# A change to a kernel

A Trainium2 kernel in raw Bass. Each change is traced through the code before it is run; then its result is given, and at the end why.

## The inputs

From the reference program:

~~~python
D_MODEL = 1024
BATCH = 1
SEQ = 256
DEPTH = 1
HEAD_DIM = 64
SB_HEADS = 8
MB_HEADS = 8
SB_WIDTH = SB_HEADS * HEAD_DIM
MB_WIDTH = MB_HEADS * HEAD_DIM
SB_QBLOCK = 128
MB_BLOCK = 256
MB_TOPK = 3
MB_QCHUNK = 64
REL_BUCKETS = 32
REL_MAX_DIST = 128
IN_WIDTH = 3 * SB_WIDTH + 3 * MB_WIDTH + 2 * D_MODEL
N_EXPERTS = 64
N_GROUPS = 8
TOPK_GROUPS = 4
TOPK_EXPERTS = 8
EXPERT_FF = 256
SHARED_FF = 256
ROUTED_SCALE = 2.5
MOE_ROW_BLOCK = 256
N_MOD = 6
EPS = 1e-6
NEG = -1e30
D_CONV = D_MODEL
CONV_WIDTH = 3
MLA_HEADS = 8
QK_NOPE = 128
QK_ROPE = 64
V_HEAD = 128
Q_LORA = 256
KV_LORA = 128
ROPE_THETA = 10000.0
Q_BLOCK = 128
MEM_LEN = 256
MEM_HEADS = 4
MEM_HEAD_DIM = D_MODEL // MEM_HEADS
N_EXPERTS_2 = 16
EXPERT_FF_2 = 1024
CAPACITY_FACTOR = 2
IN_COLS = 3 * D_CONV + Q_LORA + KV_LORA + QK_ROPE + 2 * D_MODEL
_drawn_inputs = setup_inputs
def setup_inputs(seed=0):
    out = dict(first_inputs(seed))
    for name, value in second_inputs(seed + 1).items():
        if name != "x":
            out[name + "_2"] = value
    return out
def setup_inputs(seed=0):
    import zlib
    import numpy as np
    out = dict(_drawn_inputs(seed))
    spreads = {}
    factors = {'norm_mix_g_2': 2.917,
     'conv_b_2': 4.249,
     'q_norm_g_2': 8.0,
     'kv_norm_g_2': 8.0,
     'b_gate_2': 8.0,
     'norm_mem_g_2': 8.0,
     'norm_memkv_g_2': 8.0,
     'norm_moe_g_2': 10.209,
     'norm_final_g_2': 8.031}
    for name, (base, spread) in spreads.items():
        noise = np.random.default_rng([zlib.crc32(name.encode()), seed]).standard_normal(out[name].shape)
        drawn = base * np.exp(spread * noise) if base else spread * noise
        out[name] = __import__('jax').numpy.asarray(drawn.astype(out[name].dtype))
    for name, factor in factors.items():
        out[name] = (out[name] * factor).astype(out[name].dtype)
    return out
~~~

## The kernel

This version passes the check below. Parts that the changes do not touch are left out, as marked.

~~~python
import math
from contextlib import ExitStack
import numpy as np
import concourse.bass as bass
from concourse import mybir
F32 = mybir.dt.float32
F32R = mybir.dt.float32r
I32 = mybir.dt.int32
ALU = mybir.AluOpType
ACT = mybir.ActivationFunctionType
AX = mybir.AxisListType.X
P = 128
D = 1024
KT = D // P
T = 256
TT = T // P
EPS = 1e-6
NEG = -1e30
HEADS = 8
# ... lines 20 to 29 left out
MLA_NOPE, MLA_ROPE, MLA_V = 128, 64, 128
QL, KVL = 256, 128
MEMH = 4
RING, SLOT = 6, 4096
BANKS = 7
PAD = 383
VEC = {}
for _name, _rows in (("c", 8), ("b_ada", 48), ("norm1_g", 8), ("norm2_g", 8), ("final_g", 8), ("norm_mix_g_2", 8),
                     ("norm_mem_g_2", 8), ("norm_memkv_g_2", 8), ("norm_moe_g_2", 8), ("norm_final_g_2", 8)):
    VEC[_name] = (sum(n for _, n in VEC.values()), _rows)
VEC2 = {}
for _name, _rows in (("b_gate_2", 16), ("conv_w_2", 24), ("conv_b_2", 8), ("q_norm_g_2", 2), ("kv_norm_g_2", 1),
                     ("rel_bias", 8)):
# ... lines 43 to 46 left out
def shape_tables():
# ... lines 48 to 50 left out
    before = (r[:, None] < r[None, :]).astype(np.float32)
# ... lines 52 to 58 left out
    half = MLA_ROPE // 2
# ... lines 60 to 72 left out
    bucket = np.where(n < 16, n, np.minimum(large, 31))
    onehot = (np.arange(32)[:, None] == bucket[None, :]).astype(np.float32)
# ... lines 75 to 85 stand in the diff
CHUNKS_B += [("w_in_2", _c, 512, 8) for _c in (1024, 1536, 2048, 2560, 3520, 4032, 4544, 5056)]
CHUNKS_B += [(_w, _c, 512, 8) for _w in ("w_conv_out_2", "w_mla_out_2", "w_mix_out_2", "w_mem_q_2", "w_mem_out_2")
# ... lines 88 to 95 left out
SLOT_A, NA = slots_of(CHUNKS_A, 0)
SLOT_B, NAB = slots_of(CHUNKS_B, NA)
NB = NAB - NA
SPLIT = [("a", n) for n, c in enumerate(CHUNKS_A) if c[0] not in WHOLE] + \
# ... lines 100 to 112 stand in the diff
        JOBS += [f"av{_s - 2}"]
JOBS += [f"br{_b}_{_j}" for _j in range(4) for _b in ("s", "m")] + [f"again{j}" for j in range(4)] + [f"out{j}" for j in range(4)] + ["ms2", "route1"]
# ... lines 115 to 118 left out
for _s in range(HEADS + 2):
# ... lines 120 to 129 left out
for _s in range(MEMH + 1):
    if _s < MEMH:
        JOBS += [f"mS{_s}"]
    if _s >= 1:
        JOBS += [f"mP{_s - 1}", f"mO{_s - 1}"]
# ... lines 135 to 143 stand in the diff
def build(nc, a, out):
    ctx = ExitStack()
    with ctx:
# ... lines 147 to 162 left out
        mod = sb("mod", [P, 48])
        items = sb("items", [P, 2, TT, ITEMS])
        small = sb("small", [P, 192])
# ... lines 166 to 173 left out
        def tiles(i, n=KT):
            return buf(i, n * T).rearrange("p (k t) -> p k t", t=T)
        ident = cst[:, C_ID:C_ID + P]
        before = cst[:, C_BEFORE:C_BEFORE + P]
        after = cst[:, C_AFTER:C_AFTER + P]
        ones = cst[:, C_ONES:C_ONES + P]
        mask3 = cst[:, C_BEFORE:C_BEFORE + 3 * P]
        iota = cst[:, C_IOTA:C_IOTA + P]
        xT, hT = tiles(0), tiles(1)
        QK = tiles(2, 16)
        V1 = buf(4).rearrange("p (t f) -> p t f", t=TT)
        G1 = tiles(5, 16)
        OT = tiles(7)
        merged = tiles(2)
        memK, memV = tiles(11), buf(12).rearrange("p (t f) -> p t f", t=TT)
        xN, memN = (buf(i).rearrange("p (t f) -> p t f", t=TT) for i in (4, 5))
        memT = tiles(10)
        sq = [tiles(8), tiles(9)]
        vec_rows = buf(6, 256, 0).rearrange("p (a c) -> p a c", a=2)
        csil = buf(6, 8, 256)
        cs32 = buf(6, 256, 512).rearrange("p (k c) -> p k c", k=KT)
        ada_rows = [buf(6, 512, 1024), buf(6, 512, 1536)]
        relb = buf(3, HEADS * P, 1024).rearrange("p (h c) -> p h c", h=HEADS)
# ... lines 197 to 209 left out
        def rstd_of(n):
            return buf(8, T, (n % 2) * T)
# ... lines 212 to 233 left out
        g_conv, g_mla = tiles(4), tiles(3)
# ... lines 235 to 262 left out
        def vcol(name, k):
            table, off = (VEC, 0) if name in VEC else (VEC2, P)
            return vec[:, off + table[name][0] + k:off + table[name][0] + k + 1]
        def vcols(name):
            table, off = (VEC, 0) if name in VEC else (VEC2, P)
            return vec[:, off + table[name][0]:off + table[name][0] + table[name][1]]
# ... lines 269 to 275 left out
        bank_full = [sem(f"bank{i}_full") for i in range(BANKS)]
        bank_free = [sem(f"bank{i}_free") for i in range(BANKS)]
        squares_ready, mean_ready, rstd_ready, normed = (sem(n) for n in ("squares_ready", "mean_ready", "rstd_ready", "normed"))
# ... lines 279 to 285 left out
        gates_exp, gates_ready = sem("gates_exp_ready"), sem("gates_ready")
# ... lines 287 to 298 left out
        acc_ready, acc_read = sem("accumulators_ready"), sem("accumulators_read")
# ... lines 300 to 306 left out
        def full(eng, name):
            eng.wait_ge(bank_full[AT[name][0]], AT[name][1] + 1)
            return bank(name)
        def evacuated(eng, name):
            eng.wait_ge(bank_free[AT[name][0]], AT[name][1] + 1)
        def frees(ins, name):
            ins.then_inc(bank_free[AT[name][0]], 1)
        def where(chunk_id):
            part, n = chunk_id
            chunks, at, base, loads = (CHUNKS_A, SLOT_A, 0, load_a) if part == "a" else (CHUNKS_B, SLOT_B, NA, load_b)
# ... lines 317 to 325 left out
        def _(sp):
            def load(ap, spec, done):
                name, c0, cols, k = spec
                if spec[:3] == ("w_in_2", 3072, 512):
                    dst = ap.rearrange("p (k c) -> p k c", k=k)
                    src = a[name][0].rearrange("(k p) c -> p k c", p=P)
# ... lines 332 to 381 left out
            with sp.Fori(0, TURNS2) as i:
                for c in range(24):
                    s = (NA + NB + c) % RING
                    sp.wait_ge(used_b, i * 24 + (NB + c - RING + 1))
                    if c < 16:
                        dst = ring[:, s, :].rearrange("p (g k) -> p g k", g=2)
                        for g, w in enumerate(("w_exp_gate_2", "w_exp_up_2")):
                            src = a[w][0, i * 4 + c // 4].rearrange("(p k) f -> p (k f)", p=P)
                            sp.dma_start(dst[:, g], src[:, (c % 4) * 2 * FF2:((c % 4) + 1) * 2 * FF2]).then_inc(load_b[s], 16)
# ... lines 391 to 395 left out
            for j in range(2):
                evacuated(sp, f"oN{2 * j + 1}")
                sp.dma_start(out[0, j * P:(j + 1) * P, :], buf(6, D, j * D)).then_inc(out_done, 16)
            sp.wait_ge(out_done, 32)
        def arrived(eng, chunk_id):
            _, done, value = where(chunk_id)
            eng.wait_ge(done, value)
        def arrived_moe1(eng, i, c):
            s = (NA + c) % RING
            base = sum(pieces(CHUNKS_A[m]) for m in range(len(CHUNKS_A)) if SLOT_A[m] % RING == s)
            eng.wait_ge(load_a[s], i * 32 + 16 * (base + 2))
        def arrived_moe2(eng, i, c):
            s = (NA + NB + c) % RING
            base = sum(pieces(CHUNKS_B[m]) for m in range(len(CHUNKS_B)) if SLOT_B[m] % RING == s)
            parts = [2] * 16 + [4] * 8
            mine = [m for m in range(24) if (NA + NB + m) % RING == s]
            eng.wait_ge(load_b[s], i * (16 * sum(parts[m] for m in mine)) + 16 * (base + sum(parts[m] for m in mine if m <= c)))
        @block.gpsimd
        def _(pool):
# ... lines 415 to 432 left out
        def _(act):
            A = nc.scalar.activation
            def copy_out(name, dst, src=None):
                src = full(act, name) if src is None else src
                frees(A(dst, src, ACT.Copy), name)
            turns_a = [None]
            def high(k, quarters=range(4)):
                if k >= len(SPLIT):
                    return
                for q in quarters:
                    if q == 0:
                        arrived(act, SPLIT[k])
                        part, n = SPLIT[k]
                        m = (SLOT_A if part == "a" else SLOT_B)[n] + 1
                        if part == "a":
                            if m >= RING:
                                act.wait_ge(used_a, m - RING + 1)
                        elif m - NA < RING:
                            act.wait_ge(used_a, turns_a[0] * 6 + (m - RING + 1))
                        else:
                            act.wait_ge(used_b, m - NA - RING + 1)
                    whole, _, hi = split_views(k, q)
                    A(hi, whole, ACT.Copy).then_inc(w_high, 1)
            def x_high_part(name, half):
                k = slice(4 * half, 4 * half + 4)
                A(PARTS[name][0][:, k, :], WHOLE_X[name][:, k, :], ACT.Copy).then_inc(x_high, 1)
# ... lines 459 to 463 left out
            for table, half in ((VEC, 0), (VEC2, 1)):
                for name, (r0, n) in table.items():
                    src = a[name]
                    if name == "rel_bias":
                        act.dma_start(vec_rows[r0:r0 + n, half, 0:32], src).then_inc(rows_in, 16)
                        continue
                    if name == "conv_w_2":
                        src = src[0].rearrange("w (k c) -> (w k) c", c=P)
                    elif len(src.shape) == 1:
                        src = src.rearrange("(k c) -> k c", c=P)
                    else:
                        src = src[0].rearrange("(k c) -> k c", c=P)
                    act.dma_start(vec_rows[r0:r0 + n, half, :], src).then_inc(rows_in, 16)
            evacuated(act, "vec")
            A(csil, vcols("c"), ACT.Silu).then_inc(csil_ready, 1)
# ... lines 479 to 481 left out
            def rms_act(n):
                act.wait_ge(mean_ready, n + 1)
                A(rstd_of(n), rstd_of(n), ACT.Ln).then_inc(act_step, 1)
                act.wait_ge(act_step, n + 1)
                A(rstd_of(n), rstd_of(n), ACT.Exp, scale=-0.5).then_inc(rstd_ready, 1)
# ... lines 487 to 489 left out
            high(0)
            def ada_copy(n):
# ... lines 492 to 500 stand in the diff
                    if g < 2:
# ... lines 502 to 505 left out
            for h in range(HEADS):
# ... lines 507 to 509 left out
                act.sem_inc(bias_staged, 1)
            normed_high("h1", 1)
            for c in range(6):
                high(5 + c)
                for j in range(2):
                    nm = f"in{c}_{j}"
                    if c in (0, 1, 3, 4):
                        m = 4 * (c - (c > 2)) + 2 * j
                        if m < 12:
                            act.wait_ge(bias_out, 16)
# ... lines 520 to 529 stand in the diff
                    A(sc_L, ps[:, 0:W3], ACT.Abs, scale=HD ** -0.5).then_inc(sb_abs, 1)
                    act.wait_ge(sb_abs, 3 * s + 1)
                    A(sc_L, sc_L, ACT.Exp, scale=-1.0).then_inc(sb_abs, 1)
                    act.wait_ge(sb_abs, 3 * s + 2)
                    act.wait_ge(cst_in, 48)
                    A(sc_L, sc_L, ACT.Ln, bias=ones[:, 0:1]).then_inc(sb_abs, 1)
                    act.wait_ge(at_max, s + 1)
                    A(sc_p[s % 2][:, 0:P], sc_p[s % 2][:, 0:P], ACT.Exp, bias=mx1[:, s % 2, 0:1],
# ... lines 538 to 546 stand in the diff
                    A(sc_a[h % 2], sc_a[h % 2], ACT.Exp).then_inc(sb_exp, 1)
# ... lines 548 to 554 left out
            evacuated(act, "av6")
# ... lines 556 to 565 stand in the diff
                    high(16)
# ... lines 567 to 571 left out
            for k in range(KT):
                if k % 4 == 0:
                    act.wait_ge(normed, 4 + k // 4 + 1)
                A(hT[:, k, :], hT[:, k, :], ACT.Identity, bias=mod[:, 24 + k:25 + k]).then_inc(act_func, 1)
            act.wait_ge(route_ready, 1)
            A(rt[:, 0:P], rt[:, 0:P], ACT.Exp, scale=-1.0).then_inc(act_func, 1)
            for j in range(4):
# ... lines 579 to 583 left out
                A(dst, full(act, nm).rearrange("p (c k) -> p c k", k=KT), ACT.Copy).then_inc(hn_high, 1)
# ... lines 585 to 589 left out
            with act.Fori(0, turns1) as i:
                for j in range(PAIRS_PER_TURN):
                    act.wait_ge(used_a, i * 6 + (NA + 3 * j + 2))
                    A(gu_s, psum[:, 5, :], ACT.Copy).then_inc(gu_copied, 1)
                    act.wait_ge(turned, i * 2 + (j + 1))
                    act.wait_ge(aT_ready, i * 2 + (j + 1))
                    A(sil1, psum[:, 6, 0:256], ACT.Silu).then_inc(sil_ready, 1)
                    act.wait_ge(pT_copied, i * 2 + (j + 1))
                    act.wait_ge(y0_done, i * 2 + (j + 1))
                    A(y_hi[:, 0:512], psum[:, 4, :], ACT.Copy, scale=wslot[:, j:j + 1]).then_inc(y_high0, 1)
                    act.wait_ge(used_a, i * 6 + (NA + 3 * j + 3))
                    A(y_hi[:, 512:D], psum[:, 7, :], ACT.Copy, scale=wslot[:, j:j + 1]).then_inc(y_high1, 1)
            rms_act(3)
            kb = SPLIT_AT[("b", 0)]
# ... lines 604 to 613 left out
            A(rstd_lo, rstd_lo, ACT.Ln).then_inc(act_func, 1)
            act.wait_ge(act_func, 10)
            A(rstd_lo, rstd_lo, ACT.Exp, scale=-0.5).then_inc(act_func, 1)
# ... lines 617 to 629 left out
            for s in range(HEADS + 2):
                if s < HEADS:
                    act.wait_ge(at_max, HEADS + s + 1)
                    for t in range(TT):
                        ins = A(at_p[s % 2][:, t * T:(t + 1) * T], bank(f"ls{s}")[:, t * T:(t + 1) * T], ACT.Exp,
                                bias=mx2[:, s % 2, t:t + 1], scale=(MLA_NOPE + MLA_ROPE) ** -0.5,
                                accum_out=sm2[:, s % 2, t:t + 1])
                    frees(ins, f"ls{s}")
                def fill(n):
# ... lines 639 to 641 left out
                    elif n >= 8:
                        ps = full(act, nm)
                        for t in range(2):
                            m = 2 * (n - 8) + t
# ... lines 646 to 653 stand in the diff
                    fill(2 * s)
# ... lines 655 to 661 left out
            x_high_part("conv", 0)
# ... lines 663 to 671 stand in the diff
            x_high_part("yn", 0)
            high(kb + 15)
# ... lines 674 to 683 left out
            for s in range(MEMH + 1):
                if s < MEMH:
                    act.wait_ge(at_max, 2 * HEADS + s + 1)
                    for t in range(TT):
                        ins = A(at_p[s % 2][:, t * T:(t + 1) * T], bank(f"mS{s}")[:, t * T:(t + 1) * T], ACT.Exp,
                                bias=mx2[:, s % 2, t:t + 1], scale=T ** -0.5, accum_out=sm2[:, s % 2, t:t + 1])
# ... lines 690 to 708 left out
            act.sem_inc(y20_copied, 1)
            with act.Fori(0, TURNS2) as i:
                for e in range(4):
                    act.wait_ge(used_b, i * 24 + (NB + 4 * e + 4))
                    A(gu_s, psum[:, 5 + 2 * (e % 2), :], ACT.Copy).then_inc(gu2_copied, 1)
# ... lines 714 to 719 left out
                A(y_s[:, 0:512], psum[:, 5, :], ACT.Copy).then_inc(y20_copied, 1)
            rms_act(7)
        @block.vector
        def _(dve):
            V = nc.vector
            steps = [0]
            def step(ins):
                ins.then_inc(dve_step, 1)
                steps[0] += 1
                return steps[0]
            def after_step(n=None):
                dve.wait_ge(dve_step, steps[0] if n is None else n)
            def low_part(k, quarters=range(4)):
                if k >= len(SPLIT):
                    return
                for q in quarters:
                    dve.wait_ge(w_high, 4 * k + q + 1)
                    whole, lo, hi = split_views(k, q)
                    V.tensor_tensor(lo, whole, hi.bitcast(F32), ALU.subtract).then_inc(w_low, 1)
# ... lines 739 to 752 left out
            for h in range(HEADS):
                ins = V.tensor_scalar(relb[0:32, h, :], ones[0:32, :], vcol("rel_bias", h)[0:32, :], None, ALU.mult)
# ... lines 755 to 764 stand in the diff
                frees(V.tensor_scalar(rstd_of(n), ps[:, 0:T], 1.0 / D, EPS, ALU.mult, ALU.add), name)
                evacuated(dve, name)
                dve.sem_inc(mean_ready, 1)
            def scaled(n, dst, src, gain, shift=None):
                dve.wait_ge(rstd_ready, n + 1)
# ... lines 770 to 775 left out
                if shift is not None:
                    after_step()
                    for k in range(KT):
                        ins = V.tensor_scalar(dst[:, k, :], dst[:, k, :], shift(k), None, ALU.add)
                        if k % 4 == 3:
# ... lines 781 to 790 stand in the diff
            x_low_part("mem", 0)
            x_low_part("mem", 1)
            low_part(0)
            NF = 4 * ADA_FIRST
            dve.wait_ge(mod_full, ADA_FIRST)
            V.tensor_tensor(mod[:, 0:NF], psum[:, 7, 0:NF], vcols("b_ada")[:, 0:NF], ALU.add).then_inc(mod_ready, 1)
            dve.wait_ge(mod_ready, 1)
            step(V.scalar_tensor_tensor(gs[:, 0:8], mod[:, 8:16], 1.0, vcols("norm1_g"), ALU.add, ALU.mult))
            after_step()
            low_part(1)
            scaled(1, hT, xT, lambda k: gs[:, k:k + 1], shift=lambda k: mod[:, k:k + 1])
            low_part(2)
            low_part(3)
            low_part(4)
            x_low_part("h1", 0)
            x_low_part("h1", 1)
            for c in range(6):
                low_part(5 + c)
# ... lines 809 to 814 stand in the diff
                    z = ps
# ... lines 816 to 835 left out
                if 1 <= s <= HEADS:
# ... lines 837 to 842 left out
                    dve.sem_inc(sb_arg, 1)
# ... lines 844 to 851 left out
                if 1 <= s <= HEADS:
# ... lines 853 to 869 stand in the diff
            after_step()
# ... lines 871 to 876 stand in the diff
                frees(V.tensor_tensor(G1[:, 8 + 2 * j:10 + 2 * j, :], ps, G1[:, 8 + 2 * j:10 + 2 * j, :], ALU.mult), f"brm_{j}")
                evacuated(dve, f"brs_{j}")
                evacuated(dve, f"brm_{j}")
                V.tensor_tensor(merged[:, 2 * j:2 * j + 2, :], merged[:, 2 * j:2 * j + 2, :], G1[:, 8 + 2 * j:10 + 2 * j, :],
                                ALU.add).then_inc(merged_ready, 1)
# ... lines 882 to 888 left out
            def residual(name, m0, gate):
                ps = full(dve, name)
                for t in range(2):
                    ins = V.scalar_tensor_tensor(xT[:, m0 + t, :], ps[:, t * T:(t + 1) * T], gate(m0 + t), xT[:, m0 + t, :],
                                                 ALU.mult, ALU.add)
# ... lines 894 to 902 stand in the diff
                t, half = j // 2, j % 2
                v = lambda ap: ap[:, t, :].rearrange("p (k c) -> p c k", k=KT)[:, 64 * half:64 * half + 64, :]
# ... lines 905 to 924 left out
            dve.sem_inc(route_ready, 1)
# ... lines 926 to 983 left out
            dve.sem_inc(route_ready, 1)
# ... lines 985 to 1002 left out
            dve.sem_inc(route_ready, 1)
# ... lines 1004 to 1020 left out
            dve.sem_inc(route_ready, 1)
# ... lines 1022 to 1055 left out
            def gather_copy(quarter, count):
                dve.wait_ge(gathered, count)
                V.tensor_copy(xg1[:, 2 * quarter:2 * quarter + 2, :],
                              psum[:, 4 + 3 * (quarter % 2), :].rearrange("p (k c) -> p k c", k=2)).then_inc(g_copied, 1)
            def transposed_copy(pair, count):
                dve.wait_ge(pT_done, count)
# ... lines 1062 to 1064 left out
            dve.sem_inc(aT_ready, 1)
# ... lines 1066 to 1070 left out
            with dve.Fori(0, turns1) as i:
                for j in range(PAIRS_PER_TURN):
# ... lines 1073 to 1084 left out
                    V.scalar_tensor_tensor(y_lo[:, 512:D], psum[:, 7, :], wslot[:, j:j + 1], y_hi32[:, 512:D], ALU.mult, ALU.subtract)\
                     .then_inc(y_copied, 1)
# ... lines 1087 to 1113 stand in the diff
            V.tensor_tensor(lsq, low[:, 0:3, :], low[:, 0:3, :], ALU.mult).then_inc(squares_ready, 1)
            low_part(kb + 2)
# ... lines 1116 to 1120 left out
            dve.sem_inc(q_scaled, 1)
# ... lines 1122 to 1128 left out
            for j in range(3):
                ps = full(dve, f"rot{j}")
                ms = (4 + 2 * j, 5 + 2 * j) if j < 2 else (3,)
# ... lines 1132 to 1142 left out
            def softmax_max(name, h, scale):
# ... lines 1144 to 1146 left out
                V.tensor_scalar(mx2[:, h % 2, :], mx2[:, h % 2, :], scale, None, ALU.mult).then_inc(at_max, 1)
# ... lines 1148 to 1174 left out
                        conv_tile(m)
                        conv_tile(m + 1)
# ... lines 1177 to 1193 stand in the diff
            low_part(kb + 14)
            for j in range(4):
# ... lines 1196 to 1200 left out
                V.tensor_tensor(yn[:, 2 * j:2 * j + 2, :], yn[:, 2 * j:2 * j + 2, :], g, ALU.add).then_inc(merged_ready, 1)
# ... lines 1202 to 1207 left out
            def plain_residual(name, m0):
                ps = full(dve, name).rearrange("p (k t) -> p k t", t=T)
# ... lines 1210 to 1218 stand in the diff
            x_low_part("h5", 1)
            low_part(kb + 18)
# ... lines 1221 to 1225 left out
            x_low_part("mo", 1)
# ... lines 1227 to 1235 stand in the diff
            V.tensor_reduce(mx2[:, 0, :], ps[:, 0:TT * E2].rearrange("p (t e) -> p t e", t=TT), AX, ALU.max,
# ... lines 1237 to 1258 left out
            dve.sem_inc(route_ready, 1)
# ... lines 1260 to 1267 left out
            for ahead in (g2_copied, aT2_ready, y21_copied):
                dve.sem_inc(ahead, 1)
            with dve.Fori(0, TURNS2) as i:
# ... lines 1271 to 1291 left out
                dve.wait_ge(used_b, i * 24 + (NB + 24))
# ... lines 1293 to 1301 stand in the diff
            for j in range(4):
# ... lines 1303 to 1305 left out
        def _(pe):
# ... lines 1307 to 1309 left out
            def start(name):
                opened.append(name)
                b, use = AT[name]
                if use:
                    pe.wait_ge(bank_free[b], use)
                return bank(name)
            def done(ins, name):
                ins.then_inc(bank_full[AT[name][0]], 1)
# ... lines 1318 to 1338 left out
            def project_whole(name, w, src, m):
                ps = start(name)
                nk = w.shape[1]
                for t in range(2):
                    for k in range(nk):
                        ins = mm(ps[:, t * T:(t + 1) * T], w[:, k, (m + t) * P:(m + t + 1) * P], src[:, k, :],
                                 start=(k == 0), stop=(k == nk - 1))
# ... lines 1346 to 1355 stand in the diff
                name, _, cols, k = (CHUNKS_A if part == "a" else CHUNKS_B)[n]
# ... lines 1357 to 1363 left out
            chunk_a = lambda n, cols=None: chunk("a", n)
            chunk_b = lambda n, cols=None: chunk("b", n)
            def used(sem_, slots=2):
                pe.sem_inc(sem_, slots)
# ... lines 1368 to 1386 left out
            def columns(n):
                evacuated(pe, f"ada{n}")
                for b in range(4):
                    m = 4 * n + b
                    ins = mm(psum[:, 7, m:m + 1], ada_rows[n % 2][:, b * P:(b + 1) * P], sel_col, start=True, stop=True)
                ins.then_inc(mod_full, 1)
            def modulation(n, place):
                w = chunk_a(place, 512)
                ps = start(f"ada{n}")
                for k in range(2):
                    for q in range(4):
                        ins = mm(ps[32 * q:32 * q + 32, :], cs32[:, 2 * q + k, :], w[:, 2 * q + k, :],
                                 start=(k == 0), stop=(k == 1))
                done(ins, f"ada{n}")
                full(pe, f"ada{n}")
                used(used_a, 1)
                if n == ADA_FIRST:
# ... lines 1404 to 1419 stand in the diff
            pe.wait_ge(relb_ready, 1)
# ... lines 1421 to 1424 left out
            for c in range(6):
                w = chunk_a(IN_A[c], 512)
                for j in range(2):
                    if c in (2, 5):
                        project_rows(f"in{c}_{j}", w, ("h1", 0), j)
                    else:
# ... lines 1431 to 1439 stand in the diff
            for s in range(HEADS + 2):
                if s < HEADS:
# ... lines 1442 to 1451 left out
                    if s % 2 == 0:
                        w_g = chunk_a(IN_A[c], 512)
                    project(f"in{c}_{s % 2}", w_g, ("h1", 0), 2 * (s % 2))
# ... lines 1455 to 1460 stand in the diff
                    ps = start(f"skip{h}")
# ... lines 1462 to 1466 left out
                    p = sc_p[h % 2]
# ... lines 1468 to 1473 stand in the diff
                    pe.wait_ge(sb_a, h + 1)
# ... lines 1475 to 1495 left out
            for j in range(4):
                if j % 2 == 0:
                    w = chunk_a(n0 + 12 + j // 2)
                project(f"out{j}", w, ("merged", 0), 2 * (j % 2))
                if j % 2:
                    full(pe, f"out{j}")
                    used(used_a)
            mean_square(2, sq[1])
            pe.wait_ge(wr1_in, 16)
            pe.wait_ge(act_func, KT)
            ps = start("route1")
            for t in range(TT):
                for k in range(KT):
# ... lines 1509 to 1597 left out
            with pe.Fori(0, turns1) as i:
                for j in range(PAIRS_PER_TURN):
# ... lines 1600 to 1617 left out
                    for b in range(4):
                        src = gu_s[:, 256 * (b // 2) + b % 2:256 * (b // 2) + 256:2]
# ... lines 1620 to 1641 left out
                        ins.then_inc(used_a if half else y0_done, 1)
# ... lines 1643 to 1651 stand in the diff
            full(pe, "ckv")
            used(used_b)
            for c in range(2):
                w = chunk_b(1 + c, 512)
                for j in range(2):
                    project(f"xc{2 * c + j}", w, ("h4", 0), 2 * j)
# ... lines 1658 to 1664 stand in the diff
                    done(mm(ps[:, T:2 * T], ones, lsq[:, 2, :], start=True, stop=True), "msq")
# ... lines 1666 to 1715 left out
            def fill(n):
# ... lines 1717 to 1796 left out
            for j in range(4):
# ... lines 1798 to 1801 left out
                if j % 2:
                    full(pe, f"mo{j}")
                    used(used_b)
            assert n == len(CHUNKS_B)
            mean_square(6, sq[1])
            pe.wait_ge(wr2_in, 16)
            pe.wait_ge(normed, 14)
            ps = start("route2")
            for t in range(TT):
# ... lines 1811 to 1849 left out
            pe.sem_inc(pwT2_done, 1)
            pe.sem_inc(scattered2, 1)
            for m in range(0, KT, 2):
                mm(psum[:, m // 2, :], zeros, cst[:, 0:512], start=True, stop=False, skip_group_check=True)
            with pe.Fori(0, TURNS2) as i:
# ... lines 1855 to 1894 left out
                pe.wait_ge(y20_copied, i + 2)
# ... lines 1896 to 1902 stand in the diff
                ps = start(f"oN{j}")
# ... lines 1904 to 1924 left out
~~~

## The check

Each version is built for the chip and then run in the instruction-level simulator with its race detector on. The run must end, and the outputs must be finite and agree with the reference within bounds. A version can fail by a data race, a semaphore race, a deadlock, NaN or inf, wrong values, a read of memory that it has not written, or a refusal by the build. The simulator fills memory that was never written with NaN and refuses most reads of bytes that still belong to an earlier tile.

## Change 1, to the kernel above

~~~diff
--- before.py
+++ after.py
@@ -75,11 +75,12 @@
     return {"cst": cst, "rope": rope, "buckets": onehot}
 ADA_FIRST, ADA = 4, 12
 IN_A = {}
-CHUNKS_A = [("w_ada", 512 * _j, 512, 8) for _j in range(ADA_FIRST)] + [("w_mem_kv_2", 512 * _j, 512, 8) for _j in range(4)]
+START = "kaakaakk"
+CHUNKS_A = [("w_ada" if _x == "a" else "w_mem_kv_2", 512 * START[:_i].count(_x), 512, 8) for _i, _x in enumerate(START)]
 for _c in range(10):
     IN_A[_c] = len(CHUNKS_A)
     CHUNKS_A += [("w_in", 512 * _c, 512, 8)]
-    CHUNKS_A += [("w_ada", 512 * _j, 512, 8) for _j in range(ADA_FIRST + 2 * _c, min(ADA_FIRST + 2 * _c + 2, ADA))]
+    CHUNKS_A += [("w_ada", 512 * _j, 512, 8) for _j in range(ADA_FIRST + _c, min(ADA_FIRST + _c + 1, ADA))]
 CHUNKS_A += [("w_branch_sb", 0, 1024, 4), ("w_branch_mb", 0, 1024, 4), ("w_out", 0, 512, 8), ("w_out", 512, 512, 8),
              ("shared_gu", 0, 0, 0), ("w_down_sh", 0, 1024, 2)]
 CHUNKS_B = [("w_in_2", 3072, 512, 8), ("w_in_2", 0, 512, 8), ("w_in_2", 512, 512, 8), ("w_uq_2", 0, 1536, 2), ("w_ukv_2", 0, 2048, 1)]
@@ -100,13 +101,15 @@
         [("b", n) for n, c in enumerate(CHUNKS_B) if c[0] not in WHOLE]
 SPLIT_AT = {x: k for k, x in enumerate(SPLIT)}
 JOBS = ["vec"] + [f"memT{j}" for j in range(4)] + [f"xT{j}" for j in range(4)] + ["ms0", "ms1"]
-JOBS += [f"ada{_j}" for _j in range(ADA_FIRST)] + [f"memkv{_g}_{_j}" for _g in range(4) for _j in range(2)]
+for _i, _x in enumerate(START):
+    _n = START[:_i].count(_x)
+    JOBS += [f"ada{_n}"] if _x == "a" else [f"memkv{_n}_{_j}" for _j in range(2)]
 JOBS += [f"rel{h}" for h in range(HEADS)]
 for _c in range(6):
-    JOBS += [f"in{_c}_{_j}" for _j in range(2)] + [f"ada{_j}" for _j in range(ADA_FIRST + 2 * _c, min(ADA_FIRST + 2 * _c + 2, ADA))]
+    JOBS += [f"in{_c}_{_j}" for _j in range(2)] + [f"ada{_j}" for _j in range(ADA_FIRST + _c, min(ADA_FIRST + _c + 1, ADA))]
 for _s in range(HEADS + 2):
     if _s < HEADS:
-        JOBS += [f"z{_s}", f"s{_s}", f"in{6 + _s // 2}_{_s % 2}"]
+        JOBS += [f"z{_s}", f"s{_s}", f"in{6 + _s // 2}_{_s % 2}"] + ([f"ada{ADA_FIRST + 6 + _s // 2}"] if _s in (1, 3) else [])
     if 1 <= _s <= HEADS:
         JOBS += [f"skip{_s - 1}", f"pT{_s - 1}"]
     if _s >= 2:
@@ -135,9 +138,12 @@
 JOBS += [f"mo{j}" for j in range(4)] + ["ms6", "route2"] + [f"gN{j}" for j in range(4)]
 JOBS += ["affT", "selT", "rank2"]
 JOBS2 = ["ms7"] + [f"oN{j}" for j in range(4)]
-AT = {name: (n % BANKS, n // BANKS) for n, name in enumerate(JOBS)}
-for _n, _name in enumerate(JOBS2):
-    AT[_name] = ((len(JOBS) + _n) % BANKS, (len(JOBS) + _n) // BANKS)
+AT, _next = {}, 0
+for _name in JOBS + JOBS2:
+    if _name == "ms3" and _next % BANKS == 3:
+        _next += 1
+    AT[_name] = (_next % BANKS, sum(b == _next % BANKS for b, _ in AT.values()))
+    _next += 1
 assert len(AT) == len(JOBS) + len(JOBS2)
 def last_uses(names):
     return list({AT[n][0]: n for n in names}.values())
@@ -492,9 +498,11 @@
                 if n >= 2:
                     act.wait_ge(mod_full, n - 1)
                 copy_out(f"ada{n}", ada_rows[n % 2])
-            for n in range(ADA_FIRST):
-                ada_copy(n)
-            for g in range(4):
+            for i, x in enumerate(START):
+                g = START[:i].count(x)
+                if x == "a":
+                    ada_copy(g)
+                    continue
                 high(g + 1)
                 for j in range(2):
                     nm = f"memkv{g}_{j}"
@@ -520,10 +528,10 @@
                         copy_out(nm, QK[:, m:m + 2, :], full(act, nm).rearrange("p (k t) -> p k t", t=T))
                     else:
                         copy_out(nm, V1[:, j, 512 * (c // 3):512 * (c // 3) + 512])
-                for n in range(ADA_FIRST + 2 * c, min(ADA_FIRST + 2 * c + 2, ADA)):
-                    ada_copy(n)
+                ada_copy(ADA_FIRST + c)
             for s in range(HEADS + 2):
                 if s < HEADS:
+                    high(11 + s // 2, (2 * (s % 2), 2 * (s % 2) + 1))
                     ps = full(act, f"z{s}")
                     if s >= 1:
                         act.wait_ge(sb_rest, s)
@@ -538,9 +546,10 @@
                       accum_out=sm1[:, s % 2, 0:1])
                     A(sc_p[s % 2][:, P:W3], sc_p[s % 2][:, P:W3], ACT.Exp, bias=mx1[:, s % 2, 1:2],
                       accum_out=sm1[:, s % 2, 1:2]).then_inc(at_exp, 1)
-                    high(11 + s // 2, (2 * (s % 2), 2 * (s % 2) + 1))
                     nm = f"in{6 + s // 2}_{s % 2}"
                     copy_out(nm, G1[:, 2 * s:2 * s + 2, :], full(act, nm).rearrange("p (k t) -> p k t", t=T))
+                    if s in (1, 3):
+                        ada_copy(ADA_FIRST + 6 + s // 2)
                 if 1 <= s <= HEADS:
                     h = s - 1
                     act.wait_ge(sb_arg, s)
@@ -556,10 +565,10 @@
             full(act, "pT7")
             x_high_part("O", 0)
             x_high_part("O", 1)
+            high(15)
             evacuated(act, "in9_1")
-            for q in range(4):
-                A(G1[:, 4 * q:4 * q + 4, :], G1[:, 4 * q:4 * q + 4, :], ACT.Exp, scale=-1.0).then_inc(gates_exp, 1)
-            high(15)
+            for q in (0, 2, 1, 3):
+                A(G1[:, 4 * q:4 * q + 4, :], G1[:, 4 * q:4 * q + 4, :], ACT.Sigmoid).then_inc(gates_ready, 1)
             for half in range(2):
                 act.wait_ge(merged_ready, 2 * half + 2)
                 if half == 0:
@@ -646,8 +655,7 @@
                             g, k = (g_conv, m) if m < 8 else (g_mla, m - 8)
                             if n == 8:
                                 act.wait_ge(conv_ready, KT)
-                            ins = A(g[:, k, :], ps[:, t * T:(t + 1) * T], ACT.Exp, scale=-1.0,
-                                    bias=small[:, 32 + m:33 + m])
+                            ins = A(g[:, k, :], ps[:, t * T:(t + 1) * T], ACT.Identity, bias=vcol("b_gate_2", m))
                         frees(ins, nm)
                 if s < HEADS:
                     high(kb + 4 + s, (0, 1))
@@ -663,9 +671,12 @@
             x_high_part("conv", 1)
             high(kb + 12)
             evacuated(act, "lo7")
-            full(act, "fill15")
+            evacuated(act, "fill15")
             x_high_part("mla", 0)
             x_high_part("mla", 1)
+            for g in (g_conv, g_mla):
+                for half in range(2):
+                    A(g[:, 4 * half:4 * half + 4, :], g[:, 4 * half:4 * half + 4, :], ACT.Sigmoid).then_inc(gates_ready, 1)
             high(kb + 13)
             high(kb + 14)
             act.wait_ge(merged_ready, 6)
@@ -755,10 +766,16 @@
             ins.then_inc(relb_ready, 1)
             for h in range(HEADS):
                 V.memset(bias_st[:, h, T:PAD], NEG).then_inc(bias_staged, 1)
-            step(V.tensor_scalar(small[:, 32:48], vcols("b_gate_2"), -1.0, None, ALU.mult))
-            def squares(n, src, sqb):
-                V.tensor_tensor(sqb[:, 0:4, :], src[:, 0:4, :], src[:, 0:4, :], ALU.mult).then_inc(squares_ready, 1)
-                V.tensor_tensor(sqb[:, 4:8, :], src[:, 4:8, :], src[:, 4:8, :], ALU.mult).then_inc(squares_ready, 1)
+            g_sq = small[:, 32:40]
+            step(V.tensor_tensor(g_sq, vcols("final_g"), vcols("final_g"), ALU.mult))
+            def squares(src, sqb, j, gain_sq=None):
+                if gain_sq is None:
+                    k = slice(2 * j, 2 * j + 2)
+                    V.tensor_tensor(sqb[:, k, :], src[:, k, :], src[:, k, :], ALU.mult).then_inc(squares_ready, 1)
+                    return
+                for k in (2 * j, 2 * j + 1):
+                    ins = V.scalar_tensor_tensor(sqb[:, k, :], src[:, k, :], gain_sq[:, k:k + 1], src[:, k, :], ALU.mult, ALU.mult)
+                ins.then_inc(squares_ready, 1)
             def mean(n):
                 name = f"ms{n}"
                 ps = full(dve, name)
@@ -781,10 +798,10 @@
                             ins.then_inc(normed, 1)
             for j in range(4):
                 evacuated(dve, f"memT{j}")
-            squares(0, memT, sq[0])
+                squares(memT, sq[0], j)
             for j in range(4):
                 evacuated(dve, f"xT{j}")
-            squares(1, xT, sq[1])
+                squares(xT, sq[1], j)
             mean(0)
             mean(1)
             scaled(0, memT, memT, lambda k: vcol("norm_memkv_g_2", k))
@@ -809,6 +826,7 @@
             for s in range(HEADS + 2):
                 if s < HEADS:
                     h = s
+                    low_part(11 + s // 2, (2 * (s % 2), 2 * (s % 2) + 1))
                     ps = full(dve, f"z{h}")
                     dve.wait_ge(sb_abs, 3 * h + 1)
                     step(V.tensor_scalar(sc_lb[h % 2], ps[:, 0:W3], HD ** -0.5, 0.0, ALU.mult, ALU.min))
@@ -853,17 +871,8 @@
                     h = s - 1
                     dve.wait_ge(sb_exp, h + 1)
                     V.tensor_tensor(sc_a[h % 2], sc_a[h % 2], mask3, ALU.mult).then_inc(sb_a, 1)
-                if s < HEADS:
-                    low_part(11 + s // 2, (2 * (s % 2), 2 * (s % 2) + 1))
             x_low_part("O", 0)
             x_low_part("O", 1)
-            for q in range(4):
-                dve.wait_ge(gates_exp, q + 1)
-                g = G1[:, 4 * q:4 * q + 4, :]
-                step(V.tensor_scalar(g, g, 1.0, None, ALU.add))
-                after_step()
-                step(V.reciprocal(g, g))
-            after_step()
             low_part(15)
             dve.wait_ge(mod_full, ADA)
             step(V.tensor_tensor(mod[:, NF:48], psum[:, 7, NF:48], vcols("b_ada")[:, NF:48], ALU.add))
@@ -871,6 +880,7 @@
             step(V.scalar_tensor_tensor(gs[:, 8:16], mod[:, 32:40], 1.0, vcols("norm2_g"), ALU.add, ALU.mult))
             after_step()
             for j in range(4):
+                dve.wait_ge(gates_ready, 2 + 2 * (j // 2))
                 ps = full(dve, f"brs_{j}").rearrange("p (k t) -> p k t", t=T)
                 frees(V.tensor_tensor(merged[:, 2 * j:2 * j + 2, :], ps, G1[:, 2 * j:2 * j + 2, :], ALU.mult), f"brs_{j}")
                 ps = full(dve, f"brm_{j}").rearrange("p (k t) -> p k t", t=T)
@@ -894,9 +904,8 @@
                 frees(ins, name)
             for j in range(4):
                 residual(f"out{j}", 2 * j, lambda m: mod[:, 16 + m:17 + m])
-            for j in range(4):
                 evacuated(dve, f"out{j}")
-            squares(2, xT, sq[1])
+                squares(xT, sq[1], j)
             mean(2)
             scaled(2, hT, xT, lambda k: gs[:, 8 + k:9 + k])
             def rows_low(j):
@@ -1087,27 +1096,38 @@
                     if j == 0:
                         onehots(i * 4 + 4)
             dve.wait_ge(scattered, turns1 * 2 + 1)
-            def add_accumulated(gate):
-                for m in range(KT):
+            def add_accumulated(j, gate):
+                for m in (2 * j, 2 * j + 1):
                     ps = psum[:, m // 2, (m % 2) * T:(m % 2) * T + T]
                     if gate is None:
                         ins = V.tensor_tensor(xT[:, m, :], ps, xT[:, m, :], ALU.add)
                     else:
                         ins = V.scalar_tensor_tensor(xT[:, m, :], ps, gate(m), xT[:, m, :], ALU.mult, ALU.add)
                 ins.then_inc(acc_read, 1)
-            add_accumulated(lambda m: mod[:, 40 + m:41 + m])
-            dve.wait_ge(acc_read, 1)
-            squares(3, xT, sq[1])
+            sq_g = tiles(7)
+            for j in range(4):
+                add_accumulated(j, lambda m: mod[:, 40 + m:41 + m])
+                dve.wait_ge(acc_read, j + 1)
+                squares(xT, sq[1], j)
+                squares(xT, sq_g, j, g_sq)
             mean(3)
+            dve.wait_ge(rstd_ready, 4)
+            r3, m4 = rstd_of(3), rstd_of(4)
+            ps = full(dve, "ms4")
+            step(V.scalar_tensor_tensor(m4, ps[:, 0:T], 1.0 / D, r3, ALU.mult, ALU.mult))
+            after_step()
+            step(V.tensor_tensor(m4, m4, r3, ALU.mult))
+            after_step()
+            frees(V.tensor_scalar(m4, m4, EPS, None, ALU.add), "ms4")
+            evacuated(dve, "ms4")
+            dve.sem_inc(mean_ready, 1)
             scaled(3, xT, xT, lambda k: vcol("final_g", k))
             dve.wait_ge(normed, 8)
-            squares(4, xT, sq[1])
             kb = SPLIT_AT[("b", 0)]
-            low_part(kb)
-            mean(4)
             scaled(4, hT, xT, lambda k: vcol("norm_mix_g_2", k))
             x_low_part("h4", 0)
             x_low_part("h4", 1)
+            low_part(kb)
             low_part(kb + 1)
             evacuated(dve, "cq")
             evacuated(dve, "ckv")
@@ -1177,17 +1197,10 @@
             x_low_part("conv", 0)
             x_low_part("conv", 1)
             low_part(kb + 12)
-            for q in range(4):
-                for n in range(2 * q, 2 * q + 2):
-                    evacuated(dve, f"fill{8 + n}")
-                g = (g_conv, g_mla)[q // 2][:, 4 * (q % 2):4 * (q % 2) + 4, :]
-                step(V.tensor_scalar(g, g, 1.0, None, ALU.add))
-                after_step()
-                step(V.reciprocal(g, g))
             x_low_part("mla", 0)
             x_low_part("mla", 1)
             low_part(kb + 13)
-            after_step()
+            dve.wait_ge(gates_ready, 8)
             for j in range(4):
                 ps = full(dve, f"conv{j}").rearrange("p (k t) -> p k t", t=T)
                 frees(V.tensor_tensor(yn[:, 2 * j:2 * j + 2, :], ps, g_conv[:, 2 * j:2 * j + 2, :], ALU.mult), f"conv{j}")
@@ -1210,9 +1223,8 @@
                 frees(V.tensor_tensor(xT[:, m0:m0 + 2, :], ps, xT[:, m0:m0 + 2, :], ALU.add), name)
             for j in range(4):
                 plain_residual(f"mix{j}", 2 * j)
-            for j in range(4):
                 evacuated(dve, f"mix{j}")
-            squares(5, xT, sq[1])
+                squares(xT, sq[1], j)
             mean(5)
             scaled(5, hT, xT, lambda k: vcol("norm_mem_g_2", k))
             x_low_part("h5", 0)
@@ -1227,9 +1239,8 @@
             low_part(kb + 20)
             for j in range(4):
                 plain_residual(f"mo{j}", 2 * j)
-            for j in range(4):
                 evacuated(dve, f"mo{j}")
-            squares(6, xT, sq[1])
+                squares(xT, sq[1], j)
             mean(6)
             scaled(6, hT, xT, lambda k: vcol("norm_moe_g_2", k))
             ps = full(dve, "route2")
@@ -1293,9 +1304,10 @@
                 dve.wait_ge(scattered2, i + 1)
                 V.tensor_copy(y_s[:, 512:D], psum[:, 7, :]).then_inc(y21_copied, 1)
             dve.wait_ge(scattered2, TURNS2 + 1)
-            add_accumulated(None)
-            dve.wait_ge(acc_read, 2)
-            squares(7, xT, sq[1])
+            for j in range(4):
+                add_accumulated(j, None)
+                dve.wait_ge(acc_read, 5 + j)
+                squares(xT, sq[1], j)
             mean(7)
             scaled(7, hT, xT, lambda k: vcol("norm_final_g_2", k))
             oN = buf(6).rearrange("p (t f) -> p t f", t=TT)
@@ -1346,10 +1358,10 @@
                 done(ins, name)
             def mean_square(n, sqb):
                 ps = start(f"ms{n}")
-                base = 2 * n + (n > 4)
+                base = 4 * n + (n > 4)
                 for k in range(KT):
-                    if k % 4 == 0:
-                        pe.wait_ge(squares_ready, base + k // 4 + 1)
+                    if k % 2 == 0:
+                        pe.wait_ge(squares_ready, base + k // 2 + 1)
                     ins = mm(ps[:, 0:T], ones, sqb[:, k, :], start=(k == 0), stop=(k == KT - 1))
                 done(ins, f"ms{n}")
             def chunk(part, n):
@@ -1404,16 +1416,18 @@
                     pe.wait_ge(mod_ready, 1)
                 elif n >= 1:
                     columns(n - 1)
-            for n in range(ADA_FIRST):
-                modulation(n, n)
-            for g in range(4):
-                w = chunk_a(ADA_FIRST + g, 512)
+            for i, x in enumerate(START):
+                g = START[:i].count(x)
+                if x == "a":
+                    modulation(g, i)
+                    continue
+                w = chunk_a(i)
                 for j in range(2):
                     if g < 2:
                         project(f"memkv{g}_{j}", w, ("mem", 0), 2 * j)
                     else:
                         project_rows(f"memkv{g}_{j}", w, ("mem", 0), j)
-                    if g == 0 and j == 0:
+                    if g == 2 and j == 0:
                         columns(ADA_FIRST - 1)
                 full(pe, f"memkv{g}_1")
                 used(used_a)
@@ -1431,9 +1445,7 @@
                         project(f"in{c}_{j}", w, ("h1", 0), 2 * j)
                 full(pe, f"in{c}_1")
                 used(used_a)
-                for i, n in enumerate(range(ADA_FIRST + 2 * c, min(ADA_FIRST + 2 * c + 2, ADA))):
-                    modulation(n, IN_A[c] + 1 + i)
-            columns(ADA - 1)
+                modulation(ADA_FIRST + c, IN_A[c] + 1)
             for j in range(2):
                 for c in range(6):
                     evacuated(pe, f"in{c}_{j}")
@@ -1455,6 +1467,8 @@
                     if s % 2:
                         full(pe, f"in{c}_1")
                         used(used_a)
+                    if s in (1, 3):
+                        modulation(ADA_FIRST + 6 + s // 2, IN_A[c] + 1)
                 if 1 <= s <= HEADS:
                     h = s - 1
                     pe.wait_ge(sb_rest, h + 1)
@@ -1468,6 +1482,8 @@
                     turn(ps[:, 0:P], p[:, 0:P], ident)
                     turn(ps[:, P:T], p[:, P:T], ident)
                     done(turn(ps[:, T:W3], p[:, T:W3], ident), f"pT{h}")
+                if s == 4:
+                    columns(ADA - 1)
                 if s >= 2:
                     h, r = s - 2, 64 * (s % 2)
                     ps = start(f"av{h}")
@@ -1643,9 +1659,17 @@
                     onehot_turn((j + 1) % 2)
             pe.wait_ge(y_copied, turns1 * 2 + 1)
             scatter1(1, 0, 8).then_inc(scattered, 1)
-            pe.wait_ge(acc_read, 1)
-            mean_square(3, sq[1])
-            mean_square(4, sq[1])
+            p3, p4 = start("ms3"), start("ms4")
+            assert AT["ms3"][0] > 3 and AT["ms4"][0] > 3
+            sq_g = tiles(7)
+            for k in range(KT):
+                for i, (ps, sqb) in enumerate(((p3, sq[1]), (p4, sq_g))):
+                    if k % 2 == 0:
+                        pe.wait_ge(squares_ready, 12 + k + i + 1)
+                    ins = mm(ps[:, 0:T], ones, sqb[:, k, :], start=(k == 0), stop=(k == KT - 1))
+                    if k == KT - 1:
+                        done(ins, f"ms{3 + i}")
+            pe.wait_ge(acc_read, 4)
             w = chunk_b(0)
             project("cq", w, ("h4", 0), 0)
             project("ckv", w, ("h4", 0), 2)
@@ -1658,7 +1682,7 @@
                 full(pe, f"xc{2 * c + 1}")
                 used(used_b)
                 if c == 0:
-                    pe.wait_ge(squares_ready, 11)
+                    pe.wait_ge(squares_ready, 21)
                     ps = start("msq")
                     for k in range(2):
                         mm(ps[:, 0:T], ones, lsq[:, k, :], start=(k == 0), stop=(k == 1))
@@ -1896,7 +1920,7 @@
                 scatter(0, PwT)
                 pe.wait_ge(y21_copied, i + 2)
                 scatter(4, PwT).then_inc(scattered2, 1)
-            pe.wait_ge(acc_read, 2)
+            pe.wait_ge(acc_read, 8)
             mean_square(7, sq[1])
             pe.wait_ge(normed, 16)
             for j in range(4):
~~~

### Trace

1. Hunks in order.
- `START`, `CHUNKS_A`: chunk order becomes memkv0, ada0, ada1, memkv1, ada2, ada3, memkv2, memkv3; one later `w_ada` chunk follows each of in0 to in7. Touches ring slots and `used_a`.
- `JOBS`: the same reorder of PSUM jobs; ada10 and ada11 move into the head loop.
- `AT`: one bank may be skipped before `ms3`; uses are counted per bank.
- ACT: start loop follows `START`; `ada_copy` moves; `high(11 + s // 2, ...)` and `high(15)` move earlier; gates use `Sigmoid` and `gates_ready`.
- DVE: `g_sq` in `small[:, 32:40]`; `squares` goes by quarters; `low_part` moves in the head loop; reciprocals are removed; `ms4` comes from `ms3`'s rstd; `add_accumulated` goes by quarters.
- PE: `mean_square` counts four per norm; start loop follows `START`; `columns(ADA_FIRST - 1)` moves from g == 0 to g == 2; ms3 and ms4 interleave; `acc_read` thresholds become 4 and 8.

2. Slots. Of the chunks up to in1, those other than `w_ada` take two (`used(sem_, slots=2)`), `w_ada` one (`used(used_a, 1)`). So memkv0 has slots 0,1; ada0 2; ada1 3; memkv1 4,5; ada2 6; ada3 7; memkv2 8,9; memkv3 10,11; in0 12,13; ada4 14; in1 15,16. Modulo 6 no printed pair wraps: in0 has 0,1 and in1 has 3,4. `high` for memkv1 has m = 5, below RING, so it waits on nothing in `used_a`. For memkv2 m = 9, needing `used_a` >= 4, which memkv0 (2), ada0 and ada1 supply. The ring itself does not jam here.

3. Index of the split weights. `high(5 + c)`, `high(11 + s // 2)`, `high(15)` and `high(16)` fit SPLIT = memkv0..3 (0 to 3), in0..in9 (4 to 13), then the branch weights at 14 and 15. `modulation` multiplies the raw chunk by `cs32`, so `w_ada` is outside the split. Hence SPLIT[1] is memkv1 and SPLIT[2] is memkv2, in both versions.

4. Do the low parts of memkv1 come in time for its new place? PE runs `START` at i = 0: memkv0, needing part 0. i = 1: `modulation(0, 1)`, no columns. i = 2: `modulation(1, 2)`, then `columns(0)`, so `mod_full` = 1. i = 3: memkv1 through `project("memkv1_0", ...)`, needing both parts of SPLIT[1].
High part: ACT's i = 0 runs `high(1)`, so `w_high` reaches 8. Low part: DVE's order there is unchanged by the diff:
`low_part(0)`; `dve.wait_ge(mod_full, ADA_FIRST)`; the `mod` add; `gs`; then `low_part(1)`; `scaled(1, ...)`; `low_part(2)`.
DVE reaches `low_part(1)` only when `mod_full` is 4.

5. Who raises `mod_full`? Only `columns`, one each: `columns(0)` in modulation(1), `columns(1)` in modulation(2) at i = 4, `columns(2)` in modulation(3) at i = 5, and `columns(3)` under `if g == 2 and j == 0`, after memkv2's first projection at i = 6. All but the first lie behind memkv1 on PE's in-order queue. At i = 3 the value is 1 and DVE needs 4.
PE waits for the low part of memkv1; DVE waits for increments that PE issues after memkv1. The old order had all four modulations first and `columns(3)` after memkv0's first projection, before any need of part 1; that is the condition the new order drops.

6. Could PE need no low part? The wait on `w_low` lies in left-out PE lines (1318 to 1338 or 1357 to 1363). `low_part` computes `whole - hi` and signals `w_low`, whose evident reader is PE's split product of that weight. With the wait the queues stop; an unwaited read would instead be an unordered access. The old placing of `columns` under g == 0, just ahead of memkv1, fits a real wait. Even memkv2's projection, directly ahead of `columns(3)`, needs `low_part(2)`, also behind the `mod_full` wait, so there is a second such cycle.

7. Can ACT break the cycle? Its i = 3 step runs `high(2)` and then copies memkv1 out, which needs PE to finish it. It raises neither `mod_full` nor `w_low`. Nothing outside the loop helps.

8. Remaining counts. `squares_ready`: norms 0 to 2 reach 12; the interleaved pair raises 13 to 20, with PE waits `12 + k + i + 1` = 13, 14 at k = 0 and 19, 20 at k = 6. `lsq` is 21, matching the `msq` wait; norm 5 has base 21, norm 6 base 25, norm 7 base 29. These agree.

9. The new `ms4` value is sum(g²x²)/D times rstd3 twice, plus EPS, which is the mean square of the normalised x. rstd3 sits at offset T and m4 at offset 0 of buffer 8, and `dve.wait_ge(rstd_ready, 4)` precedes the read; `evacuated(dve, "ms4")` precedes the signal to ACT. Sound as printed.

10. Banks 4 and up for ms3 and ms4 are asserted, while DVE reads accumulators in banks 0 to 3; the skill's PSUM page makes accesses collide per bank and quadrant, so these differ. PE waits `acc_read` >= 4 before `cq`. Whether the assertion holds, whether buffer 7 is free for `sq_g`, and which columns `memT{j}` fills depend on left-out lines.

11. Sigmoid gates: `b_gate_2` is added by Identity, then `evacuated(act, "fill15")` precedes the Sigmoid. DVE waits `gates_ready` 2 and 4 for G1, covering quarters 0,2 then 1,3, and 8 for the second set. That agrees.

12. Weighing: the cycle of steps 4 and 5 does not depend on timing and arises near the start, before any of the later changes runs. The forecast is a deadlock between PE at memkv1 and DVE at `mod_full` >= 4; the residual doubt is the unseen `w_low` wait.

Verdict before the run: it deadlocks (chance of passing: 5 in 100).

### Result

The version deadlocked.

~~~text
DeadlockException: Deadlock detected!
simulate(): machine quiescent with 9 timeline(s) still parked — deadlock:
  Core 0: PE waits for DVE, DVE waits for PE.
  The program has branches, so an instruction said to be still to come may never run.
  Core 0: PE is stuck at I-3574 (EventSemaphore, just before kernel.py:1344): weights_low_ready (Sem166) is 4 and must be >= 8. DVE I-1755 (TensorTensor, kernel.py:749) would add 1, but comes 3 instructions after I-1750, where DVE is stuck; 151 more instructions would add to it.
  Core 0: DVE is stuck at I-1750 (TensorTensor, kernel.py:813): mod_columns_full (Sem147) is 1 and must be >= 4. PE I-3697 (Matmult, kernel.py:1403) would add 1, but comes 112 instructions after I-3574, where PE is stuck; 10 more instructions would add to it.
  Core 0: SP is stuck at I-71 (DMACopy, kernel.py:345): chunks_used_a (Sem122) is 4 and must be >= 5. PE I-3680 (EventSemaphore, just before kernel.py:1410) would add 2, but comes 98 instructions after I-3574, where PE is stuck; 31 more instructions would add to it.
  Core 0: PL is stuck at I-714 (DMACopy, kernel.py:425): bias_staged (Sem150) is 8 and must be >= 16. ACT I-833 (EventSemaphore, just before kernel.py:516) would add 1, but comes 22 instructions after I-800, where ACT is stuck; 7 more instructions would add to it.
  Core 0: ACT is st
~~~

## Trying a fix

Steps 4 to 6 found it: PE at memkv1 holds `weights_low_ready` 4 of 8, while DVE holds `mod_columns_full` 1 of 4. `low_part(1)` must precede DVE's `mod_full` wait, and so must `low_part(2)`, because memkv2's first projection precedes `columns(3)`.

~~~diff
--- before.py
+++ after.py
@@ -809,4 +809,6 @@
             x_low_part("mem", 1)
             low_part(0)
+            low_part(1)
+            low_part(2)
             NF = 4 * ADA_FIRST
             dve.wait_ge(mod_full, ADA_FIRST)
@@ -815,7 +817,5 @@
             step(V.scalar_tensor_tensor(gs[:, 0:8], mod[:, 8:16], 1.0, vcols("norm1_g"), ALU.add, ALU.mult))
             after_step()
-            low_part(1)
             scaled(1, hT, xT, lambda k: gs[:, k:k + 1], shift=lambda k: mod[:, k:k + 1])
-            low_part(2)
             low_part(3)
             low_part(4)
~~~

DVE can now finish parts 1 and 2 with only ACT's `high(1)` and `high(2)`; the latter needs `used_a` 4, already reached before memkv1. PE then reaches `columns(3)`, and part 3 follows the modulation without a cycle. The order of parts stays the same. What remains is what the deadlock hid: quarterly squares written into `sq[1]` while projections still run, and buffer 7 as `sq_g`, whose other users are left out. Chance of passing: 72 in 100.

The patched version failed with a data race.

~~~text
RaceCondition: Single-core race (core 0)
WRITE(arena_51) without proper synchronization with prior op READ(arena_r_52) which is PE instruction #1773, but this WRITE is only synchronized with PE instructions through #1722.
Prior Instruction I-5525 :  PE Matmult out=[dt.float32@psum_set+512:[[4096, 128], [1, 256]]] in=[dt.float32r@arena_r_52_set+18432:[[26624, 128], [1, 256]], dt.float32r@ring_r_50_set+16384:[[24576, 128], [1, 128]]] start_tensor_calc=False stop_tensor_calc=False tile_size=(128, 128) tile_position=(0, 0) 
Current Instruction I-2201 : DVE TensorTensor wait:S[bank6_free]>=16 out=[dt.float32@arena_51_set+18432:[[26624, 128], [1, 512]]] in=[dt.float32@arena_51_set:[[26624, 128], [1, 512]], dt.float32@arena_51_set:[[26624, 128], [1, 512]]] op=AluOpType.mult  update:S[squares_ready]++1
~~~

### A second try, on top of the first

The deadlock is gone; a race it hid shows. DVE I-2201 writes at element 18432 = 9 * 2048, the first quarter of `sq[1]`, after `bank6_free` >= 16. Counting `JOBS`, index 111, bank 6 use 15, is `out0`. PE I-5525 still reads element 18432 of `arena_r` into `psum` 512, bank 1: `out2`, index 113. So the merged parts likely share buffer 9. Change 1 merged the residual and squares loops, squaring a quarter before `out2` and `out3` have read that operand. A repair needs all four projections complete before the first square. Splitting the loop again supplies this through `full(dve, "out3")` and keeps the quarter counts and waits. The `mix` and `mo` loops were merged in the same way, and are split too.

~~~diff
--- before.py
+++ after.py
@@ -905,4 +905,5 @@
             for j in range(4):
                 residual(f"out{j}", 2 * j, lambda m: mod[:, 16 + m:17 + m])
+            for j in range(4):
                 evacuated(dve, f"out{j}")
                 squares(xT, sq[1], j)
@@ -1224,4 +1225,5 @@
             for j in range(4):
                 plain_residual(f"mix{j}", 2 * j)
+            for j in range(4):
                 evacuated(dve, f"mix{j}")
                 squares(xT, sq[1], j)
@@ -1240,4 +1242,5 @@
             for j in range(4):
                 plain_residual(f"mo{j}", 2 * j)
+            for j in range(4):
                 evacuated(dve, f"mo{j}")
                 squares(xT, sq[1], j)
~~~

Before any square of these norms, DVE has waited for the fourth projection's bank, and PE's earlier reads complete before it. Each norm still gives four increments, so `squares_ready` stays in step, and no PE projection waits on a square, so no cycle arises. The risk lies in later unrun parts: `sq_g` in buffer 7, the banks of `ms3` and `ms4`, and the sigmoid gates. Their printed waits agree, but left-out users of those places may not. Chance of passing: 73 in 100.

The patched version passed the check.

The run confirms that both faults are gone in the simulator; a chip was not tried. The patch cures them, giving up the interleaving of squares with residual updates in norms 2, 5 and 6, and with it the overlap of the early squares with PE's later projections; the places of the operands of `mix` and `mo` stand in left-out lines. The race message bears out the shared place in buffer 9: the source that `out2` reads and the output of the square both start at element 18432. Waiting for all four projections is one repair; squares written to a free buffer would not need that wait. "whose other users are left out" is wrong: `OT = tiles(7)` is printed. "no PE projection waits on a square" is false: `mean_square` waits, and projections from `h4` and `h5` follow norms. What keeps a cycle away is that `mean_square` stands behind the four projections on PE's queue, as printed for norms 2 and 6; for norm 5 those lines are left out.

## Why change 1 failed

A queue runs in order, so an increment issued behind a wait cannot help to satisfy it. The old order kept this: all four modulations and `columns(3)` came before PE needed part 1.

The second fault was a write after another engine's read. `evacuated(dve, "out0")` orders DVE only behind PE's matmuls up to `out0`; it says nothing of `out2`. Before the change, every square of norm 2 came after `residual("out3", ...)`, whose `full` wait covers PE's reads for all four projections.

A chip would hang on the first fault too: the code itself makes two in-order instruction streams wait on each other's later semaphore increments, and the Trainium skill's page on debugging hangs names unsatisfiable semaphore waits as a cause.

The trace in hindsight. The forecast was right, by the right cause. Steps 4 and 5 decided it. Step 6 rested on a left-out PE wait, and the message settles that it exists. The patched version also removes step 6's second cycle, since it runs `low_part(2)` before the `mod_full` wait.

The trace did not follow the merging of the residual and squares loops: step 8 counted the increments of `squares_ready`, but no step asked what PE still reads from `sq[1]` when the first quarter is written. The deadlock hid that race, and the first try's forecast named the risk.

Step 10 left the bank assertion and buffer 7 open because they rested on left-out lines. The build completed, so the assertion held, and the passing run showed no race on buffer 7.

To carry over. When jobs are reordered on one engine's queue, list for each moved job the increments it needs, and check that the engine giving them does not first wait for something the moved job now precedes. When a write is moved earlier, check too which reads of its buffer its waits still cover.
